# A change to a kernel

A Trainium2 kernel in raw Bass. Each change is traced through the code before it is run; then its result is given, and at the end why.

## The inputs

From the reference program:

~~~python
D_MODEL = 1024
BATCH = 1
SEQ = 1024
DEPTH = 1
DEC_BATCH = 1
DEC_SEQ = 64
PAST_LEN = 1024
CHUNK = 64
Q_BLOCK = 128
MIX_WIDTH = D_MODEL // 2
H_A = 4
DV_A = MIX_WIDTH // H_A
DK_A = DV_A // 2
QK_A = H_A * DK_A
GATE_RANK = 16
GATE_TAU = 16.0
H_B = 8
DH_B = MIX_WIDTH // H_B
N_BRANCH = 2
N_GROUPS = 4
EXPERTS_PER_GROUP = 8
N_EXPERTS = N_GROUPS * EXPERTS_PER_GROUP
TOP_K = 2
D_EXPERT = D_MODEL // 2
MOE_BLOCK = 128
RMS_EPS = 1e-6
SPLIT_POINTS = (QK_A, 2 * QK_A, 2 * QK_A + MIX_WIDTH, 2 * QK_A + 2 * MIX_WIDTH,
                2 * QK_A + 2 * MIX_WIDTH + GATE_RANK, 2 * QK_A + 3 * MIX_WIDTH + GATE_RANK,
                2 * QK_A + 4 * MIX_WIDTH + GATE_RANK, 2 * QK_A + 5 * MIX_WIDTH + GATE_RANK)
IN_WIDTH = 2 * QK_A + 5 * MIX_WIDTH + GATE_RANK + N_BRANCH * D_MODEL
kernel_name = 'gla_stickbreak_hmoe_stream_step'
_drawn_inputs = setup_inputs
def setup_inputs(seed: int = 0) -> dict:
    key = jax.random.key(seed)
    ks = jax.random.split(key, 24)
    f32 = jnp.float32
    def nrm(k, shape, scale):
        return jax.random.normal(k, shape, f32) * scale
    return {
        'x_prompt': nrm(ks[0], (BATCH, SEQ, D_MODEL), 1.0),
        'x_sample': nrm(ks[1], (DEC_BATCH, DEC_SEQ, D_MODEL), 1.0),
        'state_gla': nrm(ks[2], (DEPTH, DEC_BATCH, H_A, DK_A, DV_A), 0.5),
        'cache_sb_k': nrm(ks[3], (DEPTH, DEC_BATCH, PAST_LEN, H_B, DH_B), 1.0),
        'cache_sb_v': nrm(ks[4], (DEPTH, DEC_BATCH, PAST_LEN, H_B, DH_B), 1.0),
        'norm_mix_gain': 1.0 + nrm(ks[5], (DEPTH, D_MODEL), 0.02),
        'w_in': nrm(ks[6], (DEPTH, D_MODEL, IN_WIDTH), D_MODEL ** -0.5),
        'w_gla_gate_up': nrm(ks[7], (DEPTH, GATE_RANK, QK_A), GATE_RANK ** -0.5),
        'b_gla_gate': nrm(ks[8], (DEPTH, QK_A), 0.02),
        'gla_norm_gain': 1.0 + nrm(ks[9], (DEPTH, DV_A), 0.02),
        'w_branch': nrm(ks[10], (DEPTH, N_BRANCH, MIX_WIDTH, D_MODEL), MIX_WIDTH ** -0.5),
        'w_out': nrm(ks[11], (DEPTH, D_MODEL, D_MODEL), D_MODEL ** -0.5),
        'norm_ffn_gain': 1.0 + nrm(ks[12], (DEPTH, D_MODEL), 0.02),
        'w_router_group': nrm(ks[13], (DEPTH, D_MODEL, N_GROUPS), D_MODEL ** -0.5),
        'b_router_group': nrm(ks[14], (DEPTH, N_GROUPS), 0.01),
        'w_router_expert': nrm(ks[15], (DEPTH, D_MODEL, N_EXPERTS), D_MODEL ** -0.5),
        'b_router_expert': nrm(ks[16], (DEPTH, N_EXPERTS), 0.01),
        'w_exp_gate': nrm(ks[17], (DEPTH, N_EXPERTS, D_MODEL, D_EXPERT), D_MODEL ** -0.5),
        'w_exp_up': nrm(ks[18], (DEPTH, N_EXPERTS, D_MODEL, D_EXPERT), D_MODEL ** -0.5),
        'w_exp_down': nrm(ks[19], (DEPTH, N_EXPERTS, D_EXPERT, D_MODEL), D_EXPERT ** -0.5),
        'norm_final_gain': 1.0 + nrm(ks[20], (D_MODEL,), 0.02),
    }
def setup_inputs(seed=0):
    import zlib
    import numpy as np
    out = dict(_drawn_inputs(seed))
    spreads = {}
    factors = {'b_gla_gate': 6.45,
     'b_router_group': 4.42,
     'b_router_expert': 3.395,
     'norm_final_gain': 25.504,
     'gla_norm_gain': 3.158,
     'cache_sb_k': 2.791}
    for name, (base, spread) in spreads.items():
        noise = np.random.default_rng([zlib.crc32(name.encode()), seed]).standard_normal(out[name].shape)
        drawn = base * np.exp(spread * noise) if base else spread * noise
        out[name] = __import__('jax').numpy.asarray(drawn.astype(out[name].dtype))
    for name, factor in factors.items():
        out[name] = (out[name] * factor).astype(out[name].dtype)
    return out
~~~

## The kernel

This version passes the check below. Parts that the changes do not touch are left out, as marked.

~~~python
from contextlib import ExitStack
import numpy as np
import concourse.bass as bass
from concourse import mybir
P = 128
D = 1024
SEQ, DEC, PAST = 1024, 64, 1024
TILES = (SEQ + DEC + P - 1) // P
PROMPT_TILES = SEQ // P
ROWS = TILES * P
SAMPLE = TILES - 1
KD = D // P
MIX = D // 2
H_A, DV = 4, 128
DK = 64
QK = H_A * DK
H_B, DH = 8, 64
PAIRS = H_B // 2
RANK = 16
GATE_TAU = 16.0
GROUPS, PER_GROUP, EXPERTS = 4, 8, 32
# ... lines 22 to 24 left out
N = 512
# ... lines 26 to 30 left out
ASSIGNED = 2 * (SEQ + DEC)
BLOCKS = EXPERTS + ASSIGNED // P
# ... lines 33 to 53 left out
    def __init__(self, engine, sem, start=0):
        self.engine, self.sem, self.start, self.count = engine, sem, start, 0
    def link(self, ins):
        self.mark(ins)
        self.wait()
# ... lines 59 to 66 left out
    for _ in range(count):
# ... lines 68 to 99 left out
def mix_in(nc, s, io):
    SLICES, STAGES, BANKS = 12, 3, 2
# ... lines 102 to 109 left out
    SPREAD = [(b, b * N, min(N, WIDTH - b * N)) for b in range((WIDTH + N - 1) // N)]
    LATE = 3
    UNITS_PAIR = 15
# ... lines 113 to 131 left out
    pe_steps, now, turn_of, prep_turn, turns = [], 0.0, {}, {}, 0
# ... lines 133 to 165 left out
    for u in range(PAIRS * UNITS_PAIR + 2):
        pair, local = divmod(u, UNITS_PAIR)
        upto = to_place * sum(shares[:u + 1]) // sum(shares)
# ... lines 169 to 185 left out
    for b, _, _ in SPREAD:
# ... lines 187 to 189 left out
    for b, _, _ in SPREAD:
# ... lines 191 to 229 left out
    for pair in range(PAIRS):
        before = (pair - 1) * UNITS_PAIR
# ... lines 232 to 235 left out
    for piece in range(8):
# ... lines 237 to 239 left out
    for b, _, _ in SPREAD:
# ... lines 241 to 245 left out
    for t in range(TILES):
        turn_at, mix_at = ended["gla_turn", t], ended["mix", t]
        before = ended["mix", t - 1] if t else ended["ends",] + 4.0
# ... lines 249 to 258 left out
    with ExitStack() as ctx:
        sb = lambda name, shape, dt=F32: ctx.enter_context(nc.sbuf_tensor(name, shape, dt))
        sem = semaphores(nc, ctx)
        ht_hi = sb("ht_hi", [P, KD, ROWS], F32R)
        ht_lo = sb("ht_lo", [P, KD, SEQ], F32R)
        w_hi = sb("w_hi", [P, SLICES, N], F32R)
        w_at = (nc.sbuf_base + 31) // 32 * 32
        sb("w_room", [P, SLICES, N])
        w_raw = nc.alloc_sbuf_tensor_at("w_raw", [P, SLICES, N], F32, offset=w_at)
        w_lo = nc.alloc_sbuf_tensor_at("w_lo", [P, SLICES, N], F32R, offset=w_at)
# ... lines 269 to 271 left out
        gate_up = sb("gate_up", [RANK, QK])
# ... lines 273 to 276 left out
        def place(name, shape, dt=F32, at=None):
            nonlocal taken
            at = taken if at is None else at
            size = 1
            for n in shape[1:]:
                size *= n
            taken = at + (size + 7) // 8 * 8
            assert taken <= room
            return nc.alloc_sbuf_tensor_at(name, shape, dt, offset=room_at + 4 * at)
# ... lines 286 to 311 left out
        p_bank = ctx.enter_context(nc.psum_tensor("p_bank", [P, BANKS, N], F32))
# ... lines 313 to 328 left out
        prepped, qk_high, turned, moved = sem("prepped"), sem("qk_high"), sem("turned_b"), sem("moved")
# ... lines 330 to 387 left out
        def load_values(sp, pair, part):
            cols = slice(pair * P, (pair + 1) * P)
# ... lines 390 to 400 left out
        def _(sp):
# ... lines 402 to 425 left out
            for _, kind, *what in sp_steps:
# ... lines 427 to 437 left out
                else:
# ... lines 439 to 477 left out
                    elif kind == "state_out":
                        (t,) = what
                        j, out = (1, io["gla_sample"]) if t == SAMPLE else (0, io["gla_prompt"])
                        rows = out.rearrange("a b h k v -> (a b h) k v")
# ... lines 482 to 496 left out
        def slice_high(act, n):
            act.wait_ge(w_loaded[n % SLICES], 16 * (n // SLICES + 1))
            cols = slice_columns(n)
# ... lines 500 to 505 left out
        def _(act):
# ... lines 507 to 527 left out
            for _, kind, *what in act_steps:
# ... lines 529 to 551 left out
                elif kind == "decay":
                    (b,) = what
                    _, at, width = SPREAD[b]
# ... lines 555 to 558 left out
                elif kind == "ln":
                    (b,) = what
                    _, at, width = SPREAD[b]
# ... lines 562 to 567 left out
                elif kind == "grow":
                    (b,) = what
                    _, at, width = SPREAD[b]
# ... lines 571 to 574 left out
                elif kind == "turned":
# ... lines 576 to 582 left out
                    for v in range(2):
                        rows = slice(v * DK, (v + 1) * DK)
# ... lines 585 to 642 left out
        def _(dve):
# ... lines 644 to 672 left out
            for _, kind, *what in dve_steps:
# ... lines 674 to 695 left out
                elif kind == "bias":
                    (b,) = what
                    _, at, width = SPREAD[b]
# ... lines 699 to 702 left out
                elif kind == "log":
                    (b,) = what
                    _, at, width = SPREAD[b]
# ... lines 706 to 708 left out
                elif kind == "clamp":
                    (b,) = what
                    _, at, width = SPREAD[b]
# ... lines 712 to 716 left out
                elif kind == "scale":
                    (t,) = what
                    cols = slice(t * QK, (t + 1) * QK)
# ... lines 720 to 770 left out
                else:
                    (m,) = what
                    first, n = prep_tiles(m)
                    cols = slice(first * P, (first + n) * P)
# ... lines 775 to 779 left out
        def _(pool):
# ... lines 781 to 790 left out
            for _, kind, *what in pool_steps:
                if kind == "low":
                    (n,) = what
                    cols = slice_columns(n)
# ... lines 795 to 834 left out
        def multiply(pe, g, k):
# ... lines 836 to 845 left out
            if ORDER[pos] == RANKS and t == 2:
                out, rows = p_bank[:, g % BANKS, 0:P], rows_of(SAMPLE)
                pe.matmul(out, w_hi[:, j, 0:P], ht_hi[:, k, rows], start=(k == 0), stop=False)
                last = pe.matmul(out, w_lo[:, j, 0:P], ht_hi[:, k, rows], start=False, stop=(k == KD - 1))
            elif t == SAMPLE:
                out, rows = p_bank[:, g % BANKS], rows_of(SAMPLE)
                pe.matmul(out, ht_hi[:, k, rows], w_hi[:, j], start=(k == 0), stop=False)
                last = pe.matmul(out, ht_hi[:, k, rows], w_lo[:, j], start=False, stop=(k == KD - 1))
            elif ORDER[pos] == RANKS:
                width = width_of(g)
                out, rows = p_bank[:, g % BANKS, 0:width], slice(t * N, t * N + width)
# ... lines 857 to 859 left out
            else:
                out, rows = p_bank[:, g % BANKS], rows_of(t)
# ... lines 862 to 869 left out
        def _(pe):
# ... lines 871 to 881 left out
            for kind, *what in pe_steps:
# ... lines 883 to 919 left out
                elif kind == "turn":
# ... lines 921 to 923 left out
                    if turn_no >= 2:
                        pe.wait_ge(moved, turn_no - 1)
# ... lines 926 to 929 left out
                elif kind == "gate":
                    (b,) = what
                    _, at, width = SPREAD[b]
                    pe.wait_ge(small_in, 16)
                    pe.wait_ge(evacuated, last_group[ORDER.index(RANKS)] + 1)
                    if b == 0:
                        pe.wait_ge(moved, turns)
# ... lines 937 to 942 left out
                elif kind == "sum":
                    (b,) = what
                    _, at, width = SPREAD[b]
# ... lines 946 to 1006 left out
                else:
# ... lines 1008 to 1016 left out
                    pe.wait_ge(moved, turn_of[u, h] + 1)
                    slot = 0 if i == SAMPLE else i
                    for j in range(n):
                        v = TILES + a + j if i == SAMPLE and a < SAMPLE else a + j
                        last = pe.matmul(o_bank[:, h, slot * DH:(slot + 1) * DH], weight_t[:, h, j * P:(j + 1) * P],
# ... lines 1022 to 1026 left out
def expert_piece(s, io, j, expert):
    return s.expert_raw[:, j], io["w_experts"][bass.ds(expert * (6 * P) + j * P, P), :]
def merge(nc, s, io, sb, sem, banks, link):
    PIECES = 2 * KD
    w_hi = [s.place(nc, f"wm_hi{w}", [P, KD, D], F32R, 2 * w * KD * D) for w in range(2)]
    w_lo = [s.place(nc, f"wm_lo{w}", [P, KD, D], F32R, (2 * w + 1) * KD * D) for w in range(2)]
    w_raw = [s.place(nc, f"wm_raw{w}", [P, KD, D], F32, (2 * w + 1) * KD * D) for w in range(2)]
# ... lines 1034 to 1054 left out
    place, picked = sb("place", [P, EXPERTS]), sb("picked", [P, 2, EXPERTS])
    slot_f = sb("slot_f", [P, 2, 2])
    slot = sb("slot", [P, TILES, 2], I32)
    late_slot, late_f = sb("late_slot", [P, TILES, 2], I32), sb("late_f", [P, TILES, 2])
    late_pick = m_b[:, 0:2 * TILES * EXPERTS].rearrange("p (c e) -> p c e", e=EXPERTS)
    empty = sb("empty", [P, 2 * (BLOCKS + 1)])
# ... lines 1061 to 1068 stand in the diff
    route_out = out[:, N:N + ROUTES]
    route_late = y[:, 0, 0:ROUTES]
    small_in = sem("merge_small_in")
# ... lines 1072 to 1077 left out
    m_turned, m_high, m_low, out_done = sem("m_turned"), sem("m_high"), sem("m_low"), sem("out_done")
    x_done, squared, meaned, rooted, h_done = (sem("x_done"), sem("squared_ffn"), sem("meaned"), sem("rooted_ffn"),
# ... lines 1080 to 1086 left out
    empty_set, table_cleared, scattered, late_scattered, late_ready = (
        sem("empty_set"), sem("table_cleared"), sem("scattered"), sem("late_scattered"), sem("late_ready"))
    def load_tile(sp, t, kind, sample=False):
# ... lines 1090 to 1096 left out
    def feed(sp, t, gates_next=True, o_after=True, output=True, x_next="prompt"):
# ... lines 1098 to 1103 left out
        if output:
            sp.wait_ge(x_done, t)
# ... lines 1106 to 1110 left out
    def sync(sp):
        load_tile(sp, 0, "o")
        for j in range(PIECES):
            src = (io["w_branch"], io["w_out"])[j // KD]
            sp.dma_start(w_raw[j // KD][:, j % KD], src[j % KD * P:(j % KD + 1) * P, :])\
# ... lines 1116 to 1124 left out
        feed(sp, 0, output=False)
        with sp.Fori(1, SAMPLE - 1) as t:
# ... lines 1127 to 1129 left out
        for j in range(6):
            sp.dma_start(*expert_piece(s, io, j, 0)).then_inc(s.first_loaded[j], 16)
        feed(sp, SAMPLE, gates_next=False, o_after=False, x_next="sample")
        feed(sp, SAMPLE + 1, gates_next=False, o_after=False, x_next=None)
    def first_branch(pe, which):
        for k in range(which * KD // 2, (which + 1) * KD // 2):
            first, final = k % 4 == 0, k % 4 == 3
            pe.wait_ge(w_split, k + 1)
            for n in range(D // N):
                cols = slice(n * N, (n + 1) * N)
                pe.matmul(y[:, which, cols], o_hi[:, k], w_hi[0][:, k, cols], start=first, stop=False)
# ... lines 1141 to 1143 left out
    def branch(pe, which):
        for n in range(D // N):
            cols = slice(n * N, (n + 1) * N)
# ... lines 1147 to 1156 left out
    def output_half(pe, n):
        cols = slice(n * N, (n + 1) * N)
# ... lines 1159 to 1177 left out
    def step_pe(pe, t, branches=True, o_next=True, output=True, routes=True, first=False, second=False):
# ... lines 1179 to 1200 left out
        if output:
            if routes:
                pe.wait_ge(logits_read, t - 1)
            output_half(pe, 1).then_inc(out_done, 1)
# ... lines 1205 to 1268 left out
    def scalar(act):
# ... lines 1270 to 1272 left out
        for j in range(PIECES):
# ... lines 1274 to 1276 left out
            if j == KD:
# ... lines 1278 to 1280 left out
                act.activation(o_hi[:], turn[:], ACT.Copy).then_inc(o_high, 1)
            if j == KD + KD // 2:
                act.wait_ge(m_turned, 1)
                act.activation(m_hi[:], turn[:], ACT.Copy).then_inc(m_high, 1)
            act.wait_ge(w_loaded[j], 16)
            act.activation(w_hi[j // KD][:, j % KD], w_raw[j // KD][:, j % KD],
                           ACT.Copy).then_inc(w_high, 1)
# ... lines 1288 to 1294 left out
        act.wait_ge(x_done, TILES)
# ... lines 1296 to 1309 left out
    def choose(dve, t, base):
        chain = Chain(dve, route_chain, base)
# ... lines 1312 to 1330 left out
        dve.tensor_tensor(both[:], hot_rows[:, bass.ds(t * 2, 1)].rearrange("p a e -> p (a e)"),
                          hot_rows[:, bass.ds(t * 2 + 1, 1)].rearrange("p a e -> p (a e)"), ALU.add).then_inc(hot_done, 1)
        return chain.count
    def assign(dve, t, base, counts=y[:, 1, 0:2 * EXPERTS]):
        chain = Chain(dve, place_chain, base)
        dve.wait_ge(counted, t + 1)
        chain.link(dve.tensor_tensor(place[:], counts[:, 0:EXPERTS], s.carry[:], ALU.add))
        dve.tensor_tensor(s.carry[:], s.carry[:], counts[:, EXPERTS:], ALU.add).then_inc(counts_read, 1)
# ... lines 1339 to 1343 left out
        chain.link(dve.scalar_tensor_tensor(slot_f[:, 1], s.number[:, bass.ds(t * 2, 2)], float(P), at, ALU.mult,
                                            ALU.add))
        dve.scalar_tensor_tensor(slot[:, bass.ds(t, 1)].rearrange("p a k -> p (a k)"), slot_f[:, 0],
                                 s.nowhere[:, bass.ds(t, 1)], slot_f[:, 1], ALU.add, ALU.add).then_inc(slots_ready, 1)
        return chain.count
    ROUTE_LINKS, PLACE_LINKS = 21, 5
    def read_logits(dve, t, out=route_out):
        dve.wait_ge(routed, t + 1)
        dve.tensor_tensor(logits[:], out, b_route[:], ALU.add).then_inc(logits_read, 1)
    def mix(dve, t):
        chain = Chain(dve, m_chain, t * 2)
# ... lines 1355 to 1359 left out
        dve.tensor_tensor(m[:], m[:], m_b[:], ALU.add).then_inc(m_done, 1)
    def step_dve(dve, t, branches=True, o_next=True, output=True, routes=True):
# ... lines 1362 to 1367 left out
        if o_next:
            dve.wait_ge(o_high, t + 2)
            dve.tensor_tensor(o_lo[:], turn[:], o_hi[:].bitcast(F32), ALU.subtract).then_inc(o_low, 1)
        if output:
            dve.wait_ge(out_done, t)
            dve.wait_ge(x_in, t * 16)
            dve.wait_ge(x_stored, t * 16)
            dve.tensor_tensor(x_new[:], out[:], x_t[:], ALU.add).then_inc(x_done, 1)
        if branches:
            dve.wait_ge(m_high, t + 1)
            dve.tensor_tensor(m_lo[:], turn[:], m_hi[:].bitcast(F32), ALU.subtract).then_inc(m_low, 1)
        if output:
            dve.wait_ge(squared, t)
            dve.tensor_scalar(stat[:, 1:2], stat[:, 0:1], 1.0 / D, EPS, ALU.mult, ALU.add).then_inc(meaned, 1)
# ... lines 1382 to 1388 left out
    def share(dve, t):
        chain = Chain(dve, share_chain, t * SHARE_LINKS)
# ... lines 1391 to 1393 left out
        chain.link(dve.tensor_reduce(total[:], odds[:, 0], X, ALU.add))
# ... lines 1395 to 1398 left out
    def late(dve):
        chain = Chain(dve, late_chain)
        dve.wait_ge(counts_read, TILES + 1)
        dve.wait_ge(place_chain, TILES * PLACE_LINKS)
        extra, upto, start, zero = (blocks_f[:, j] for j in range(4))
        chain.link(dve.tensor_scalar(blocks_i[:], s.carry[:], float(P - 1), None, ALU.add))
        chain.link(dve.tensor_scalar(blocks_i[:], blocks_i[:], 7, None, ALU.arith_shift_right))
        chain.link(dve.tensor_scalar(extra, blocks_i[:], -1.0, 0.0, ALU.add, ALU.max))
        chain.link(dve.memset(zero, 0.0))
        chain.link(dve.tensor_tensor_scan(upto, extra, zero, zero[:, 0:1], ALU.add, ALU.add))
        chain.link(dve.tensor_tensor(start, upto, extra, ALU.subtract))
        chain.link(dve.tensor_scalar(start, start, float(EXPERTS - 1), float(P), ALU.add, ALU.mult))
# ... lines 1411 to 1413 left out
        chain.link(dve.tensor_reduce(pick, late_pick, X, ALU.add))
        chain.link(dve.tensor_tensor(pick, pick, s.at[:], ALU.add))
# ... lines 1416 to 1431 stand in the diff
            pool.indirect_dma_start(io["slot_table"], bass.IndirectOffsetOnAxis(ap=slots[0:rows, t, j:j + 1], axis=0),
                                    entry[0:rows, t, j], None, bounds_check=SLOTS - 1,
                                    oob_is_err=False).then_inc(done, 16)
    def vector(dve):
        dve.sem_inc(counts_read, 1)
        dve.memset(s.carry[:], 0.0).then_inc(cleared, 1)
        dve.wait_ge(cleared, 1)
        for j in range(PIECES):
            if j == 1:
                dve.wait_ge(o_high, 1)
                dve.tensor_tensor(o_lo[:], turn[:], o_hi[:].bitcast(F32), ALU.subtract).then_inc(o_low, 1)
            if j == KD:
                mix(dve, 0)
                dve.wait_ge(o_high, 2)
                dve.tensor_tensor(o_lo[:], turn[:], o_hi[:].bitcast(F32), ALU.subtract).then_inc(o_low, 1)
            dve.wait_ge(w_high, j + 1)
            dve.tensor_tensor(w_lo[j // KD][:, j % KD], w_raw[j // KD][:, j % KD],
                              w_hi[j // KD][:, j % KD].bitcast(F32), ALU.subtract).then_inc(w_split, 1)
            if j == KD + KD // 2:
                dve.wait_ge(m_high, 1)
                dve.tensor_tensor(m_lo[:], turn[:], m_hi[:].bitcast(F32), ALU.subtract).then_inc(m_low, 1)
        dve.wait_ge(small_in, 48)
        step_dve(dve, 1, routes=False)
        with dve.Fori(2, SAMPLE) as t:
            step_dve(dve, t)
        step_dve(dve, SAMPLE, o_next=False)
        dve.wait_ge(out_done, TILES)
        dve.wait_ge(x_in, 16 * TILES)
        dve.wait_ge(x_stored, 16 * TILES)
        dve.tensor_tensor(x_new[:], out[:], x_t[:], ALU.add).then_inc(x_done, 1)
        dve.wait_ge(squared, TILES)
        dve.tensor_scalar(stat[:, 1:2], stat[:, 0:1], 1.0 / D, EPS, ALU.mult, ALU.add).then_inc(meaned, 1)
# ... lines 1464 to 1476 left out
    def gpsimd(pool):
        pool.memset(empty[:], float(NOWHERE)).then_inc(empty_set, 1)
# ... lines 1479 to 1482 left out
        for t in range(TILES + 1):
# ... lines 1484 to 1489 left out
            if t:
# ... lines 1491 to 1494 left out
                scatter(pool, slot, t - 1, scattered)
    def late_scatter(pool):
        pool.wait_ge(late_ready, 1)
        more = pool.value_load(s.owner[0:1, BLOCKS + 1:BLOCKS + 2])
        with pool.If(more > 0):
# ... lines 1500 to 1502 left out
    link.late, link.late_scatter, link.late_ready = late, late_scatter, late_ready
    link.x_stored, link.h_stored, link.scattered = x_stored, h_stored, scattered
    link.x_done, link.h_done, link.hot_done, link.b_done, link.out_done, link.squared = (
        x_done, h_done, hot_done, b_done, out_done, squared)
    link.gain, link.m, link.m_b, link.h_new, link.unread = gain, m, m_b, h_new, unread
    return sync, tensor, scalar, vector, gpsimd
def experts(nc, s, io, sb, sem, banks, link):
    G0, U0, G1, U1, D0, D1 = range(6)
# ... lines 1511 to 1519 stand in the diff
    opened = s.place(nc, "opened", [P, FF], F32, 24 * N + 3 * D)
    hidden = s.place(nc, "hidden", [P, FF], F32, 24 * N + 3 * D + FF)
    x_hi = s.place(nc, "x_hi", [P, KD, P], F32R, 4 * KD * D + 8 * D)
    x_lo = s.place(nc, "x_lo", [P, KD, P], F32R, 4 * KD * D + 9 * D)
    a_hi = s.place(nc, "a_hi", [P, FK, P], F32R, 4 * KD * D + 10 * D)
    a_lo = s.place(nc, "a_lo", [P, FK, P], F32R, 4 * KD * D + 10 * D + FF)
    table, later = sb("table", [EXPERTS, P, 2]), sb("later", [LATER, P, 2])
    frame, share = sb("frame", [P, BLOCKS + 1], I32), sb("share", [P, BLOCKS + 1])
# ... lines 1528 to 1533 left out
    listed_later = banks[:, 7, 2 * EXPERTS:2 * EXPERTS + 2 * LATER].rearrange("p (a e) -> p a e", a=2)
    table_in, table_turned, frame_ready, share_ready = (
        sem("table_in"), sem("table_turned"), sem("frame_ready"), sem("share_ready"))
# ... lines 1537 to 1543 stand in the diff
    gu_used, d_used = sem("gu_used"), sem("d_used")
    gate_open, a_done, a_turned, a_high, a_low = (sem("gate_open"), sem("a_done"), sem("a_turned"), sem("a_high"),
                                                  sem("a_low"))
    y_moved, y_scattered = sem("y_moved"), sem("y_scattered")
    gather_set, scatter_set = sem("gather_set"), sem("scatter_set")
# ... lines 1549 to 1591 stand in the diff
        else:
            pe.wait_ge(gathered, i * 16)
            pe.wait_ge(x_low, i)
# ... lines 1595 to 1601 stand in the diff
            pe.wait_ge(split[j], i + 2)
            for kk in range(HALF):
                k = (j // 2) * HALF + kk
# ... lines 1605 to 1628 stand in the diff
        pe.wait_ge(a_done, i + 1)
        pe.wait_ge(a_low, i)
        for k in range(FK):
            last = pe.transpose(turn_a[:, k], hidden[:, k * P:(k + 1) * P], s.ident[:])
        last.then_inc(a_turned, 1)
    def tensor(pe):
        pe.sem_inc(gu_used, 4)
        pe.sem_inc(d_used, 2)
        pe.wait_ge(link.x_done, TILES)
        pe.wait_ge(table_in, 16)
        for a in range(2):
            pe.transpose(listed[:, a], table[:, :, a], s.ident[0:EXPERTS, 0:EXPERTS]).then_inc(table_turned, 1)
# ... lines 1641 to 1675 stand in the diff
        pool.wait_ge(rows_zeroed, 2)
    link.first_high, link.zero_rows = first_high, zero_rows
    link.x_second, link.x_nat, link.y_out = x_second, x_nat, y_out
    def rows_high(act, i):
        act.wait_ge(x_turned, i + 1)
        act.wait_ge(gu_used, i * 4 + 4)
        act.activation(x_hi[:], turn_x[:], ACT.Copy).then_inc(x_high, 1)
    def open_gate(act, i):
        act.wait_ge(gu_used, i * 4 + 8)
        act.wait_ge(a_done, i)
        act.activation(opened[:], gu[:, 0], ACT.Silu).then_inc(gate_open, 1)
    def hidden_high(act, i):
        act.wait_ge(a_turned, i + 1)
        act.wait_ge(d_used, i * 2 + 2)
        act.activation(a_hi[:], turn_a[:], ACT.Copy).then_inc(a_high, 1)
    def move_y(act, i, first=False, done=None):
        act.wait_ge(d_used, i * 2 + 4)
# ... lines 1693 to 1720 stand in the diff
        act.activation(frame[:, 0:EXPERTS], listed[:, 0], ACT.Copy).then_inc(frame_ready, 1)
# ... lines 1722 to 1743 stand in the diff
        move_y(act, end - 2, done=link.prev_moved)
        hidden_high(act, end - 1)
        for o in range(2, 5):
            link.square_rows(act, o)
        link.square_slots(act, 0)
# ... lines 1749 to 1757 stand in the diff
    def hide(dve, i):
        dve.wait_ge(gate_open, i + 1)
        dve.wait_ge(a_turned, i)
        dve.tensor_tensor(hidden[:], opened[:], gu[:, 1], ALU.mult).then_inc(a_done, 1)
# ... lines 1762 to 1798 stand in the diff
        link.add_prev(dve)
        for o in range(1, 5):
# ... lines 1801 to 1804 left out
        dve.wait_ge(d_used, end * 2 + 2)
# ... lines 1806 to 1810 left out
    def gpsimd(pool):
        last_frame = pool.to_reg(SEQ + DEC - 1)
        def gather_rows(pool, at, rows, done=gathered):
            pool.indirect_dma_start(rows, None, io["h_mid"], bass.IndirectOffsetOnAxis(ap=at, axis=0),
                                    bounds_check=last_frame, oob_is_err=False).then_inc(done, 16)
        def gather(pool, i):
# ... lines 1817 to 1819 left out
            pool.sem_inc(gather_begun, 1)
            gather_rows(pool, gather_at[:], x_nat)
        def scatter_y(pool, i):
# ... lines 1823 to 1825 left out
            pool.sem_inc(scatter_begun, 1)
            pool.indirect_dma_start(io["x_mid"], bass.IndirectOffsetOnAxis(ap=scatter_at[:], axis=0), y_out, None,
                                    bounds_check=last_frame, oob_is_err=False, compute_op=ALU.add).then_inc(y_scattered, 16)
# ... lines 1829 to 1831 left out
        gather_rows(pool, frame[:, 0:1], x_nat, first_gathered)
        gather_rows(pool, frame[:, 1:2], x_second)
        link.late_scatter(pool)
        pool.dma_start(later[:], io["slot_table"][EXPERTS * P:SLOTS, :].rearrange("(b p) a -> b p a", p=P)).then_inc(
# ... lines 1836 to 1839 left out
        end = count_of(pool)
        with pool.Fori(2, end - 2) as i:
# ... lines 1842 to 1845 left out
        pool.wait_ge(y_scattered, end * 16 - 32)
        pool.sem_inc(slots_begun, 1)
# ... lines 1848 to 1854 stand in the diff
    at, at_prompt, at_sample = sb("slot_at", [P, 2], I32), sb("slot_at_prompt", [P, 2], I32), sb("slot_at_sample", [P, 2], I32)
    weight, number, only, shifted = (sb("slot_weight", [P, 2]), sb("slot_number", [P, 2]), sb("slot_only", [P, 2]),
# ... lines 1857 to 1874 left out
    def load_rows(sp, orders):
        for o in orders:
            t, h = ORDER[o], height(o)
            sp.dma_start(rows[o][0:h], io["x_mid"][t * P:t * P + h, :]).then_inc(x_in[o], 16)
    def sync(sp):
        for o, t in enumerate(ORDER):
            sp.wait_ge(normed, o + 1)
            if t == SAMPLE:
                sp.dma_start(io["y_sample"][0], rows[o][0:DEC]).then_inc(sample_rows, 16)
            else:
                sp.dma_start(io["y_prompt"][0, t * P:(t + 1) * P, :], rows[o]).then_inc(prompt_rows, 16)
# ... lines 1886 to 1888 left out
    def square_of(act, order, x, column, h=P):
# ... lines 1890 to 1892 left out
        act.activation(stat[0:h, 1, column:column + 1], stat[0:h, 0, column:column + 1], ACT.Copy, bias=EPS).then_inc(meaned, 1)
    def square_rows(act, o):
        act.wait_ge(x_in[o], 16)
        square_of(act, SQUARES[o], rows[o][0:height(o)], o, height(o))
    def square_slots(act, w):
        act.wait_ge((prev_added, last_added)[w], 1)
        square_of(act, SQUARES[f"slots{w}"], x_slots[w], TILES + w)
    lists = Link()
    def slot_lists(dve, frames, shares):
        chain = lists.chain = Chain(dve, list_chain)
# ... lines 1903 to 1906 left out
    def match_slots(dve, spread_t):
        chain = lists.chain
# ... lines 1909 to 1913 left out
        chain.link(dve.scalar_tensor_tensor(only[:, 0:1], twice[:], float(NOWHERE), number[:, 0:1], ALU.mult, ALU.add))
        dve.tensor_copy(at_prompt[:], only[:]).then_inc(placed, 1)
        chain.link(dve.tensor_scalar(shifted[:], only[:], float(SEQ), float(NOWHERE), ALU.is_lt, ALU.mult))
        chain.link(dve.tensor_tensor(shifted[:], shifted[:], only[:], ALU.add))
        dve.tensor_scalar(at_sample[:], shifted[:], float(SEQ), None, ALU.subtract).then_inc(placed, 1)
# ... lines 1919 to 1928 left out
    def add_prev(dve):
        dve.wait_ge(slots_in[0], 16)
        dve.wait_ge(prev_moved, 1)
        dve.tensor_tensor(x_slots[0], x_slots[0], link.y_out, ALU.add).then_inc(prev_added, 1)
    def add_shared(dve, shared):
        dve.wait_ge(slots_in[1], 16)
        dve.wait_ge(shared_done, 1)
        dve.tensor_tensor(x_slots[1], x_slots[1], shared.rearrange("p k c -> p (k c)"), ALU.add).then_inc(shared_added, 1)
    def add_last(dve, y):
        dve.wait_ge(shared_added, 1)
        dve.scalar_tensor_tensor(x_slots[1], y[:], weight[:, 1:2], x_slots[1], ALU.mult, ALU.add).then_inc(last_added, 1)
    def norm_rows(dve, o):
# ... lines 1941 to 1944 left out
        dve.scalar_tensor_tensor(rows[o][h], rows[o][h], stat[h, 2, o:o + 1], gain[h], ALU.mult, ALU.mult).then_inc(normed, 1)
    def norm_slots(dve, w):
        column = TILES + w
        dve.wait_ge(rooted, SQUARES[f"slots{w}"] + 1)
# ... lines 1949 to 1983 left out
    link.load_rows, link.square_rows, link.square_slots, link.slot_lists = load_rows, square_rows, square_slots, slot_lists
    link.match_slots = match_slots
    link.spread_rows, link.shared_rows, link.prev_moved = spread_rows, shared_rows, prev_moved
    link.add_prev, link.add_shared, link.add_last = add_prev, add_shared, add_last
    link.norm_rows, link.norm_slots = norm_rows, norm_slots
# ... lines 1989 to 1991 left out
def feed_forward(nc, s, io):
    with ExitStack() as ctx:
        sb = lambda name, shape, dt=F32: ctx.enter_context(nc.sbuf_tensor(name, shape, dt))
        sem = semaphores(nc, ctx)
        s.room_at = (nc.sbuf_base + 31) // 32 * 32
        sb("weights_room", [P, 4 * KD * D + 11 * D])
        s.expert_raw = s.place(nc, "we_raw", [P, 6, 4 * N], F32, 0)
        banks = ctx.enter_context(nc.psum_tensor("banks_ffn", [P, 8, N], F32))
        link = Link()
# ... lines 2001 to 2005 left out
        def _(sp):
# ... lines 2007 to 2011 left out
        def _(pe):
# ... lines 2013 to 2015 left out
        def _(act):
# ... lines 2017 to 2019 left out
        def _(dve):
# ... lines 2021 to 2023 left out
        def _(pool):
# ... lines 2025 to 2030 left out
class Shared:
    def __init__(self, nc, ctx):
        sb = lambda name, shape, dt=F32: ctx.enter_context(nc.sbuf_tensor(name, shape, dt))
# ... lines 2034 to 2042 left out
        self.first_loaded = [ctx.enter_context(nc.semaphore(f"we_first_loaded{j}")) for j in range(6)]
        self.owner = sb("owner", [1, BLOCKS + 2], I32)
    def place(self, nc, name, shape, dt, at):
        return nc.alloc_sbuf_tensor_at(name, shape, dt, offset=self.room_at + 4 * at)
def build(nc, ins, outs):
    scratch = {n: nc.dram_tensor(n, shape, dt, kind="Internal").ap() for n, (shape, dt) in SCRATCH.items()}
    io = {**ins, **outs, **scratch}
# ... lines 2050 to 2067 left out
    for which, name in enumerate(("w_exp_gate", "w_exp_up")):
# ... lines 2069 to 2095 left out
~~~

## The check

Each version is built for the chip and then run in the instruction-level simulator with its race detector on. The run must end, and the outputs must be finite and agree with the reference within bounds. A version can fail by a data race, a semaphore race, a deadlock, NaN or inf, wrong values, a read of memory that it has not written, or a refusal by the build. The simulator fills memory that was never written with NaN and refuses most reads of bytes that still belong to an earlier tile.

## Change 1, to the kernel above

~~~diff
--- before.py
+++ after.py
@@ -1061,8 +1061,8 @@
     entry = sb("entry", [P, TILES, 2, 2])
     odds, pair, total = sb("odds", [P, 2, GROUPS]), sb("pair", [P, 2]), sb("total", [P, 1])
     blocks_i, blocks_f = sb("blocks_i", [P, EXPERTS], I32), sb("blocks_f", [P, 4, EXPERTS])
-    behind = m[0:1, 0:(BLOCKS - EXPERTS) * EXPERTS].rearrange("p (b e) -> p b e", e=EXPERTS)
-    owner_f = sb("owner_f", [1, BLOCKS])
+    behind = m[0:1, 0:(BLOCKS + 1 - EXPERTS) * EXPERTS].rearrange("p (b e) -> p b e", e=EXPERTS)
+    owner_f = sb("owner_f", [1, BLOCKS + 1])
     y = banks[:, 0:4].rearrange("p (w b) n -> p w (b n)", w=2)
     turn = banks[:, 4:6].rearrange("p b (k c) -> p (b k) c", c=P)
     out = banks[:, 6:8].rearrange("p b n -> p (b n)")
@@ -1416,16 +1416,16 @@
         early = late_pick[:, 0, 0:2 * TILES]
         chain.link(dve.tensor_scalar(early, s.at[:], float(P), float(NOWHERE), ALU.is_lt, ALU.mult))
         chain.link(dve.tensor_tensor(late_slot[:].rearrange("p t k -> p (t k)"), pick, early, ALU.add))
-        more = BLOCKS - EXPERTS
+        more = BLOCKS + 1 - EXPERTS
         chain.link(dve.tensor_tensor(behind, upto[0:1, :].unsqueeze(1).to_broadcast([1, more, EXPERTS]),
                                      s.iota[0:1, 0:more].unsqueeze(2).to_broadcast([1, more, EXPERTS]), ALU.is_le))
         chain.link(dve.tensor_reduce(owner_f[:, EXPERTS:], behind, X, ALU.add))
         chain.link(dve.tensor_scalar(owner_f[:, EXPERTS:], owner_f[:, EXPERTS:], float(EXPERTS - 1), None, ALU.min))
         chain.link(dve.tensor_copy(owner_f[:, 0:EXPERTS], s.iota[0:1, 0:EXPERTS]))
-        chain.link(dve.tensor_copy(s.owner[:, 0:BLOCKS], owner_f[:]))
-        chain.link(dve.tensor_scalar(s.owner[:, BLOCKS:BLOCKS + 1], upto[0:1, EXPERTS - 1:EXPERTS], float(EXPERTS),
-                                     None, ALU.add))
-        dve.tensor_copy(s.owner[:, BLOCKS + 1:BLOCKS + 2], upto[0:1, EXPERTS - 1:EXPERTS]).then_inc(late_ready, 1)
+        chain.link(dve.tensor_copy(s.owner[:, 0:BLOCKS + 1], owner_f[:]))
+        pairs = s.owner[:, BLOCKS + 1:BLOCKS + 2]
+        chain.link(dve.tensor_scalar(pairs, upto[0:1, EXPERTS - 1:EXPERTS], 1.0, None, ALU.add))
+        dve.tensor_scalar(pairs, pairs, 1, None, ALU.arith_shift_right).then_inc(late_ready, 1)
     def scatter(pool, slots, t, done):
         rows = DEC if t == SAMPLE else P
         for j in range(2):
@@ -1511,9 +1511,10 @@
     HALF = KD // 2
     FK = FF // P
     LATER = BLOCKS + 1 - EXPERTS
-    w_raw = s.expert_raw
+    ODD_AT = 2 * KD * D + 24 * N
     w_hi = s.place(nc, "we_hi", [P, 6, 4 * N], F32R, 2 * KD * D)
-    w_lo = s.place(nc, "we_lo", [P, 6, 4 * N], F32R, 2 * KD * D + 24 * N)
+    w_raw = (s.expert_raw, s.place(nc, "we_raw_odd", [P, 6, 4 * N], F32, ODD_AT))
+    w_lo = (s.place(nc, "we_lo", [P, 6, 4 * N], F32R, 0), s.place(nc, "we_lo_odd", [P, 6, 4 * N], F32R, ODD_AT))
     x_nat = s.place(nc, "x_nat", [P, D], F32, 24 * N)[:]
     y_out = s.place(nc, "y_out", [P, D], F32, 24 * N + D)[:]
     x_second = s.place(nc, "x_second", [P, D], F32, 24 * N + 2 * D)[:]
@@ -1537,7 +1538,7 @@
     later_in, later_turned, later_frame, later_share = (
         sem("later_in"), sem("later_turned"), sem("later_frame"), sem("later_share"))
     rows_zeroed = sem("rows_zeroed")
-    loaded = [sem(f"we_loaded{j}") for j in range(6)]
+    loaded = (s.first_loaded, [sem(f"we_loaded_odd{j}") for j in range(6)])
     high = [sem(f"we_high{j}") for j in range(6)]
     split = [sem(f"we_split{j}") for j in range(6)]
     first_gathered, gathered, x_turned, x_high, x_low = sem("first_gathered"), sem("gathered"), sem("x_turned"), sem("x_high"), sem("x_low")
@@ -1549,43 +1550,42 @@
     gather_begun, scatter_begun, rows_begun, slots_begun = sem("gather_begun"), sem("scatter_begun"), sem("rows_begun"), sem("slots_begun")
     def count_of(engine):
         engine.wait_ge(link.late_ready, 1)
-        return engine.value_load(s.owner[0:1, BLOCKS + 1:BLOCKS + 2], min_val=0, max_val=BLOCKS - EXPERTS) + EXPERTS
-    def load_piece(sp, j, b, expert, piece=None):
-        sp.wait_ge(split[j], b + 1)
-        _, source = expert_piece(s, io, j if piece is None else piece, expert)
-        sp.dma_start(w_raw[:, j], source).then_inc(loaded[j], 16)
+        pairs = engine.value_load(s.owner[0:1, BLOCKS + 1:BLOCKS + 2], min_val=0, max_val=(BLOCKS + 1 - EXPERTS) // 2)
+        return pairs * 2 + EXPERTS
+    def load_piece(sp, j, odd, expert):
+        _, source = expert_piece(s, io, j, expert)
+        sp.dma_start(w_raw[odd][:, j], source).then_inc(loaded[odd][j], 16)
+    def load_gates(sp, b, odd, expert):
+        for j in (G0, U0, G1, U1):
+            sp.wait_ge(gu_used, b * 4 + (j - 3))
+            load_piece(sp, j, odd, expert)
+    def load_downs(sp, b, odd, expert):
+        for j in (D0, D1):
+            sp.wait_ge(d_used, b * 2 + (j - 5))
+            load_piece(sp, j, odd, expert)
     def owner_of(sp, b):
         return sp.value_load(s.owner[0:1, bass.ds(b, 1)], min_val=0, max_val=EXPERTS - 1)
     def sync(sp):
+        sp.wait_ge(link.out_done, TILES)
+        sp.wait_ge(link.x_done, TILES)
+        for j in range(6):
+            load_piece(sp, j, 1, 1)
         sp.wait_ge(link.scattered, 16 * 2 * TILES)
         sp.dma_start(table[:], io["slot_table"][0:EXPERTS * P, :].rearrange("(b p) a -> b p a", p=P)).then_inc(table_in, 16)
-        sp.wait_ge(first_gathered, 16)
-        sp.wait_ge(gathered, 16)
-        for b in (1, 2):
-            for j in (G0, U0, G1, U1):
-                load_piece(sp, j, b, b)
+        load_gates(sp, 2, 0, 2)
+        load_gates(sp, 3, 1, 3)
+        load_downs(sp, 2, 0, 2)
         end = count_of(sp)
-        with sp.Fori(1, end - 2) as i:
-            now, later = owner_of(sp, i), owner_of(sp, i + 2)
-            for j, b, expert in ((D0, i, now), (D1, i, now), (G0, i + 2, later), (U0, i + 2, later),
-                                 (G1, i + 2, later), (U1, i + 2, later)):
-                load_piece(sp, j, b, expert)
-        expert = owner_of(sp, end - 2)
-        for j in (D0, D1):
-            load_piece(sp, j, end - 2, expert)
-        expert = owner_of(sp, end - 1)
-        for j, piece in ((G0, D0), (U0, D1)):
-            load_piece(sp, j, end, expert, piece)
-        for j in (G1, U1):
-            sp.wait_ge(split[j], end + 1)
+        with sp.Fori(4, end, 2) as i:
+            for b, odd in ((i, 0), (i + 1, 1)):
+                load_gates(sp, b, odd, owner_of(sp, b))
+                load_downs(sp, b - 1, 1 - odd, owner_of(sp, b - 1))
+        load_downs(sp, end - 1, 1, owner_of(sp, end - 1))
+        sp.wait_ge(gu_used, end * 4)
         sp.sem_inc(rows_begun, 1)
         sp.wait_ge(y_scattered, end * 16 - 32)
         sp.sem_inc(rows_begun, 1)
-        link.load_rows(sp, range(5))
-        for j in (D0, D1):
-            sp.wait_ge(split[j], end)
-        sp.sem_inc(rows_begun, 1)
-        link.load_rows(sp, range(5, TILES))
+        link.load_rows(sp, range(TILES))
     def turn_rows(pe, i, rows=x_nat, first=False):
         if first:
             pe.wait_ge(first_gathered, 16)
@@ -1595,7 +1595,7 @@
         for k in range(KD):
             last = pe.transpose(turn_x[:, k], rows[:, k * P:(k + 1) * P], s.ident[:])
         last.then_inc(x_turned, 1)
-    def gate_up(pe, i, rows_next=x_nat):
+    def gate_up(pe, i, odd, rows_next=x_nat):
         pe.wait_ge(x_low, i + 1)
         pe.wait_ge(a_done, i)
         for j in (G0, U0, G1, U1):
@@ -1605,24 +1605,24 @@
                 cols = slice(kk * FF, (kk + 1) * FF)
                 out = gu[:, j % 2]
                 pe.matmul(out, x_hi[:, k], w_hi[:, j, cols], start=(k == 0), stop=False)
-                pe.matmul(out, x_hi[:, k], w_lo[:, j, cols], start=False, stop=False)
+                pe.matmul(out, x_hi[:, k], w_lo[odd][:, j, cols], start=False, stop=False)
                 last = pe.matmul(out, x_lo[:, k], w_hi[:, j, cols], start=False, stop=(k == KD - 1))
             last.then_inc(gu_used, 1)
             if j == U0 and rows_next is not None:
                 turn_rows(pe, i + 1, rows_next)
-    def down(pe, i, slots=(D0, D1), ahead=0, moved=True):
+    def down(pe, i, odd, last_block=False):
         pe.wait_ge(a_low, i + 1)
-        if moved:
+        if not last_block:
             pe.wait_ge(y_moved, i + 1)
-        for half, j in enumerate(slots):
-            pe.wait_ge(split[j], i + 2 + ahead)
+        for half, j in enumerate((G0, U0) if last_block else (D0, D1)):
+            pe.wait_ge(split[j], i + (3 if last_block else 2))
             for kk in range(2):
                 k = half * 2 + kk
                 for n in range(2):
                     cols = slice(kk * D + n * N, kk * D + (n + 1) * N)
                     out = y[:, n * N:(n + 1) * N]
                     pe.matmul(out, a_hi[:, k], w_hi[:, j, cols], start=(k == 0), stop=False)
-                    pe.matmul(out, a_hi[:, k], w_lo[:, j, cols], start=False, stop=False)
+                    pe.matmul(out, a_hi[:, k], w_lo[odd][:, D0 + half, cols], start=False, stop=False)
                     last = pe.matmul(out, a_lo[:, k], w_hi[:, j, cols], start=False, stop=(k == FK - 1))
             last.then_inc(d_used, 1)
     def turn_hidden(pe, i):
@@ -1641,35 +1641,43 @@
         keep_awake(pe, s, link.unread, 30)
         turn_rows(pe, 0, first=True)
         keep_awake(pe, s, link.unread, 14)
-        gate_up(pe, 0, x_second)
+        gate_up(pe, 0, 0, x_second)
         turn_hidden(pe, 0)
-        gate_up(pe, 1)
+        gate_up(pe, 1, 1)
         pe.wait_ge(later_in, 16)
         for a in range(2):
             pe.transpose(listed_later[:, a], later[:, :, a], s.ident[0:LATER, 0:LATER]).then_inc(later_turned, 1)
-        down(pe, 0)
+        down(pe, 0, 0)
         turn_hidden(pe, 1)
         end = count_of(pe)
-        with pe.Fori(2, end - 1) as i:
-            gate_up(pe, i)
-            down(pe, i - 1)
-            turn_hidden(pe, i)
-        gate_up(pe, end - 1, rows_next=None)
+        with pe.Fori(2, end - 2, 2) as i:
+            for b, odd in ((i, 0), (i + 1, 1)):
+                gate_up(pe, b, odd)
+                down(pe, b - 1, 1 - odd)
+                turn_hidden(pe, b)
+        gate_up(pe, end - 2, 0)
+        down(pe, end - 3, 1)
+        turn_hidden(pe, end - 2)
+        gate_up(pe, end - 1, 1, rows_next=None)
         link.spread_rows(pe, banks[:, 7, 0:P])
-        down(pe, end - 2)
+        down(pe, end - 2, 0)
         turn_hidden(pe, end - 1)
         link.shared_rows(pe, y_out, turn_x)
-        down(pe, end - 1, (G0, U0), 1, moved=False)
-    def high_part(act, j, b):
-        act.wait_ge(loaded[j], b * 16)
+        down(pe, end - 1, 1, last_block=True)
+    def high_part(act, j, b, odd):
+        act.wait_ge(loaded[odd][j], b * 8 + (16 - 8 * odd))
         if j < D0:
             act.wait_ge(gu_used, b * 4 + (j + 1))
         else:
             act.wait_ge(d_used, b * 2 + (j - D0 + 1))
-        act.activation(w_hi[:, j], w_raw[:, j], ACT.Copy).then_inc(high[j], 1)
+        act.activation(w_hi[:, j], w_raw[odd][:, j], ACT.Copy).then_inc(high[j], 1)
+    def last_high(act, j, slot, end):
+        act.wait_ge(loaded[1][j], end * 8)
+        act.wait_ge(gu_used, end * 4 + (slot + 1))
+        act.activation(w_hi[:, slot], w_raw[1][:, j], ACT.Copy).then_inc(high[slot], 1)
     def first_high(act, j):
         act.wait_ge(s.first_loaded[j], 16)
-        act.activation(w_hi[:, j], w_raw[:, j], ACT.Copy).then_inc(high[j], 1)
+        act.activation(w_hi[:, j], w_raw[0][:, j], ACT.Copy).then_inc(high[j], 1)
     def zero_rows(pool):
         pool.memset(x_nat, 0.0).then_inc(rows_zeroed, 1)
         pool.memset(x_second, 0.0).then_inc(rows_zeroed, 1)
@@ -1693,28 +1701,28 @@
         if not first:
             act.wait_ge(y_scattered, i * 16)
         act.activation(y_out, y[:], ACT.Copy, scale=share[:, bass.ds(i, 1)]).then_inc(done or y_moved, 1)
-    def block_act(act, i, before=True, y_before=True, first_y=False, more=True, first_down=False):
+    def block_act(act, i, odd, before=True, y_before=True, first_y=False, more=True, first_down=False):
         if before:
             hidden_high(act, i - 1)
             if first_down:
                 first_high(act, D1)
             else:
-                high_part(act, D1, i - 1)
+                high_part(act, D1, i - 1, 1 - odd)
         if more:
-            high_part(act, G0, i + 1)
+            high_part(act, G0, i + 1, 1 - odd)
         if y_before:
             move_y(act, i - 2, first_y)
         if more:
-            high_part(act, U0, i + 1)
-            high_part(act, G1, i + 1)
+            high_part(act, U0, i + 1, 1 - odd)
+            high_part(act, G1, i + 1, 1 - odd)
         open_gate(act, i)
         if more:
             rows_high(act, i + 1)
-            high_part(act, U1, i + 1)
+            high_part(act, U1, i + 1, 1 - odd)
         if not before:
             first_high(act, D0)
         else:
-            high_part(act, D0, i)
+            high_part(act, D0, i, odd)
     def scalar(act):
         act.sem_inc(y_moved, 1)
         act.wait_ge(table_turned, 2)
@@ -1722,22 +1730,23 @@
         act.activation(share[:, 0:EXPERTS], listed[:, 1], ACT.Copy).then_inc(share_ready, 1)
         act.wait_ge(link.x_stored, 16 + 16 * TILES)
         rows_high(act, 0)
-        block_act(act, 0, before=False, y_before=False)
-        block_act(act, 1, y_before=False, first_down=True)
+        block_act(act, 0, 0, before=False, y_before=False)
+        block_act(act, 1, 1, y_before=False, first_down=True)
         act.wait_ge(later_turned, 2)
         act.activation(frame[:, EXPERTS:], listed_later[:, 0], ACT.Copy).then_inc(later_frame, 1)
         act.activation(share[:, EXPERTS:], listed_later[:, 1], ACT.Copy).then_inc(later_share, 1)
         act.wait_ge(share_ready, 1)
         act.wait_ge(later_share, 1)
-        block_act(act, 2, first_y=True)
+        block_act(act, 2, 0, first_y=True)
         end = count_of(act)
-        with act.Fori(3, end - 1) as i:
-            block_act(act, i)
+        with act.Fori(3, end - 1, 2) as i:
+            for b, odd in ((i, 1), (i + 1, 0)):
+                block_act(act, b, odd)
         hidden_high(act, end - 2)
         move_y(act, end - 3)
-        high_part(act, D1, end - 2)
-        high_part(act, G0, end)
-        high_part(act, U0, end)
+        high_part(act, D1, end - 2, 0)
+        last_high(act, D0, G0, end)
+        last_high(act, D1, U0, end)
         open_gate(act, end - 1)
         for o in range(2):
             link.square_rows(act, o)
@@ -1749,9 +1758,11 @@
         for o in range(5, TILES):
             link.square_rows(act, o)
         link.square_slots(act, 1)
-    def low_part(dve, j, b):
-        dve.wait_ge(high[j], b + 1)
-        dve.tensor_tensor(w_lo[:, j], w_raw[:, j], w_hi[:, j].bitcast(F32), ALU.subtract).then_inc(split[j], 1)
+    def low_part(dve, j, b, odd, slot=None):
+        slot = j if slot is None else slot
+        dve.wait_ge(high[slot], b + 1)
+        dve.tensor_tensor(w_lo[odd][:, j], w_raw[odd][:, j], w_hi[:, slot].bitcast(F32),
+                          ALU.subtract).then_inc(split[slot], 1)
     def rows_low(dve, i):
         dve.wait_ge(x_high, i + 1)
         dve.tensor_tensor(x_lo[:], turn_x[:], x_hi[:].bitcast(F32), ALU.subtract).then_inc(x_low, 1)
@@ -1762,37 +1773,37 @@
     def hidden_low(dve, i):
         dve.wait_ge(a_high, i + 1)
         dve.tensor_tensor(a_lo[:], turn_a[:], a_hi[:].bitcast(F32), ALU.subtract).then_inc(a_low, 1)
-    def block_dve(dve, i, before=True, more=True):
+    def block_dve(dve, i, odd, before=True, more=True):
         if before:
             hidden_low(dve, i - 1)
             for j in (D0, D1):
-                low_part(dve, j, i - 1)
+                low_part(dve, j, i - 1, 1 - odd)
         if more:
             for j in (G0, U0, G1):
-                low_part(dve, j, i + 1)
+                low_part(dve, j, i + 1, 1 - odd)
         hide(dve, i)
         if more:
             rows_low(dve, i + 1)
-            low_part(dve, U1, i + 1)
+            low_part(dve, U1, i + 1, 1 - odd)
     def vector(dve):
         for j in range(6):
             dve.sem_inc(split[j], 1)
-        low_part(dve, G0, 0)
-        for j in (U0, G1, U1):
-            low_part(dve, j, 0)
+        for j in (G0, U0, G1, U1):
+            low_part(dve, j, 0, 0)
         rows_low(dve, 0)
         link.late(dve)
-        block_dve(dve, 0, before=False)
+        block_dve(dve, 0, 0, before=False)
         end = count_of(dve)
-        with dve.Fori(1, end - 1) as i:
-            block_dve(dve, i)
+        with dve.Fori(1, end - 1, 2) as i:
+            for b, odd in ((i, 1), (i + 1, 0)):
+                block_dve(dve, b, odd)
         hidden_low(dve, end - 2)
-        low_part(dve, D0, end - 2)
-        low_part(dve, D1, end - 2)
-        low_part(dve, G0, end)
+        low_part(dve, D0, end - 2, 0)
+        low_part(dve, D1, end - 2, 0)
+        low_part(dve, D0, end, 1, G0)
         link.slot_lists(dve, frame[:, bass.ds(end - 2, 2)], share[:, bass.ds(end - 2, 2)])
         hide(dve, end - 1)
-        low_part(dve, U0, end)
+        low_part(dve, D1, end, 1, U0)
         link.match_slots(dve, banks[:, 7, 0:P])
         link.norm_rows(dve, 0)
         hidden_low(dve, end - 1)
@@ -1848,7 +1859,7 @@
     return sync, tensor, scalar, vector, gpsimd
 def final(nc, s, io, sb, sem, link):
     ORDER = (SAMPLE, *range(SAMPLE))
-    rows = [link.x_second] + [s.place(nc, f"x_final{o}", [P, D], F32, 8 * N + (o - 1) * D)[:] for o in range(1, TILES)]
+    rows = [link.x_second] + [s.place(nc, f"x_final{o}", [P, D], F32, (o - 1) * D)[:] for o in range(1, TILES)]
     x_slots, out_slots = [link.m_b[:], link.x_nat], [link.h_new[:], link.y_out]
     square, gain = link.m, link.gain
     stat = sb("stat_final", [P, 3, TILES + 2])
~~~

### Trace

1. Hunks in order.
 - `behind` and `owner_f` grow by one block.
 - `late`: `more` becomes 18, the owners fill indices 0..49, and index 50 holds pairs of extra blocks.
 - `experts` layout: `w_raw` and `w_lo` become two buffers, each pair sharing bytes (offset 0 and `ODD_AT`).
 - `loaded` becomes `(s.first_loaded, we_loaded_odd*)`.
 - `count_of`, `load_piece`, `load_gates`, `load_downs` and `sync` are rewritten; the last sync waits on `split` go.
 - `gate_up` and `down` take `odd`; the PE loop steps by 2.
 - `high_part`, `block_act`, `low_part` and `block_dve` take the parity; `last_high` and `first_high` fix it at 1 and 0.
 - ACT and DVE loops step by 2.
 - `final`: rows 1..8 move to `(o - 1) * D`.

2. Sizes. BLOCKS = 32 + 2176/128 = 49, so `more` = 18. `behind` needs 576 words of `m`, which by its use against 1024-wide `m_b` has 1024. `s.owner` has BLOCKS + 2 = 51 entries: 0..49 owners, 50 the pair count. `owner_f` has 50, so the copy shapes agree. `frame` and `share` have 50 columns and LATER is 18, so block 49 has a column.

3. Pair count. `pairs` = (extra + 1) >> 1, on an int32 tile. Is the arithmetic shift legal with an integer immediate on its own output? `blocks_i` is shifted by 7 in the same form, and `chain.link` puts a wait between the add and the shift. Extra is at most 17, pairs at most 9, so `max_val` = 9 holds. `end` = 32..50, always even. `late_scatter` tests `more > 0`, and pairs > 0 exactly when extra > 0. When extra is odd, one block has no slots; its table rows were covered by the former 18-row `later` load, and unoccupied slots are the NOWHERE kind that every partly filled block already has. The gather and scatter bounds checks drop them.

4. Space in words. `we_raw` 0..12288; x_nat, y_out, x_second 12288..15360; opened and hidden 15360..16384; `w_hi` 16384..28672; odd buffer 28672..40960; x_hi from 40960; the room ends at 44032. No overlap inside the experts phase except the intended raw/lo pairs. DVE writes `w_lo[odd][:, j]` in place over `w_raw[odd][:, j]`, same offsets and element size, one element read and then written at its own place. The destination is named F32R, as the matmul operand needs.

5. Does ACT finish reading raw before DVE overwrites it? `low_part` waits `high[slot] >= b + 1`, incremented by the very activation that reads raw. Closed.

6. Gate reload. Block b reuses the bytes of block b-2. `gu_used` starts at 4; piece j of block b-2 brings it to 4 + 4(b-2) + j + 1 = 4b + j - 3. The code waits `b * 4 + (j - 3)`. For b = 2, G0: 5, exactly after the first piece of block 0. PE passed `split[j]` before those matmuls, so DVE and ACT accesses are also ordered.

7. Down reload. `d_used` starts at 2; piece j of block b-2 gives 2 + 2(b-2) + (j - 3) = 2b + j - 5, the awaited value. For b = 2: 3 and 4, block 0's downs.

8. Load counts. Even b: `b * 8 + 16`, so b = 0 gives 16 and b = 2 gives 32. Odd b: `b * 8 + 8`, so 1 gives 16 and 3 gives 32. Can two DMAs in flight share a semaphore? The next load of the same parity and piece waits for a PE piece that needed the previous one, so each full 16 arrives first. The Trainium skill's DMA page asks for one semaphore per in-flight slot; this meets it. `first_loaded` gets its first 16 in `merge`, and the second only after `gu_used` or `d_used` moved.

9. Sync order, first trips. It loads all of block 1, then gates 2, gates 3, downs 2. Gates 3 needs `gu_used` 9..12 (block 1 gates); downs 2 needs block 0 downs. PE runs gate_up 0, gate_up 1, down 0, which need only blocks 0 and 1. Trip i = 4: gates 4 need block 2 gates, downs 3 need block 1 downs, gates 5 need block 3 gates, downs 4 need block 2 downs. PE order is gate_up 2, down 1, gate_up 3, down 2. No circular wait. With end = 32 the last trip is i = 30: gates 30, downs 29, gates 31, downs 30; then downs 31.

10. PE loop `Fori(2, end - 2, 2)`: for 32, i = 2..28, blocks 2..29; then 30 as even and 31 as odd. `down(end - 3, 1)` is block 29, odd. ACT loop from 3 to end-3 handles 3..30; `high_part(act, G0, i + 1, 1 - odd)` reaches 31 with parity 1. DVE loop handles 1..30. Each parity agrees with its block.

11. The last downs. `last_high` waits `loaded[1][j] >= end * 8`; block end-1 gives (end-1)*8 + 8. It waits `gu_used >= end * 4 + slot + 1`, the point where PE has finished `w_hi[:, slot]` of block end-1. `high[G0]` then is end + 1, and `low_part(..., end, 1, G0)` waits end + 1. `split[G0]` is 1 + end + 1 = end + 2, and `down` waits i + 3 = end + 2. It reads `w_hi[:, G0]` with `w_lo[1][:, D0 + half]`, written by that low part. Correct half for half.

12. Could the final downs' load hang? `load_downs(end - 1, 1)` needs 2end-3 and 2end-2, met by `down(end - 3)`. PE issues that before `gate_up(end - 1)`. Closed.

13. Final rows 1..8 occupy 0..8192, the four even gate pieces. Their last readers are in `gate_up(end - 2, 0)`, finished at `gu_used` = 4(end-2) + 8 = 4end, which sync awaits. Even downs sit at 8192..12288 and odd ones at 28672 upward, so `down(end - 2)` and `down(end - 1)` are untouched; this also replaces the removed `split` waits. `rows[0]` is x_second, last read by the transposes in `gate_up(0)`. The `y_scattered` wait of end*16-32 stays before the x_mid loads. `rows_begun` now gets two increments instead of three; no printed wait uses it, though lines are left out.

14. The early block-1 load writes 28672..40960 while `merge` may still be working. Words 28672..32768 are the upper half of `wm_lo1`, whose last matmul reader is the last `output_half`; `out_done >= TILES` covers it. What `merge` places at 32768..40960 is left out. `x_done >= TILES` covers x_t. If a split copy of the normed rows lay there, its router matmul would be unordered. The former `low_part` calls wrote the gate part of this region only after merge's DVE work, so they do not prove the earlier moment safe. ACT awaits `x_stored` before `rows_high` writes x_hi at 40960, which suggests x_new lies above the odd buffer. No printed line shows a conflict; this stays the residual risk.

15. The removed sync waits on `first_gathered` and `gathered` guarded no bytes that the new loads write: x_nat and x_second are at 12288..15360, outside both buffers. `table` still waits `scattered`.

16. Weighing: counts, parities, loop ends and tail pieces all close. The riskiest new access is the block-1 DMA into the odd buffer, closed for the printed tenant by `sp.wait_ge(link.out_done, TILES)` and, for x_t, by `x_done`. The hidden tenants at 32768..40960 leave a data race as the likeliest failure. Forecast: the version passes.

Verdict before the run: it passes the check (chance of passing: 73 in 100).

### Result

The version passed the check. It also gave the right result on a Trainium2 chip.

## Why change 1 passed

A near version failed with a semaphore race:

~~~text
SemaphoreRace: SP (I-8183) increments semaphore 177:we_loaded0 from 32 to 48 and is not ordered after Activation (I-10101)'s wait for it >= 32, which can be met by SP (I-8175) (incremented it to 32) and also by this update: on hardware the wait may pass after either.
~~~

From that version to this one:

~~~diff
--- before.py
+++ after.py
@@ -1539,5 +1539,5 @@
         sem("later_in"), sem("later_turned"), sem("later_frame"), sem("later_share"))
     rows_zeroed = sem("rows_zeroed")
-    loaded = [sem(f"we_loaded{j}") for j in range(6)]
+    loaded = (s.first_loaded, [sem(f"we_loaded_odd{j}") for j in range(6)])
     high = [sem(f"we_high{j}") for j in range(6)]
     split = [sem(f"we_split{j}") for j in range(6)]
@@ -1555,5 +1555,5 @@
     def load_piece(sp, j, odd, expert):
         _, source = expert_piece(s, io, j, expert)
-        sp.dma_start(w_raw[odd][:, j], source).then_inc(loaded[j], 16)
+        sp.dma_start(w_raw[odd][:, j], source).then_inc(loaded[odd][j], 16)
     def load_gates(sp, b, odd, expert):
         for j in (G0, U0, G1, U1):
@@ -1666,5 +1666,5 @@
         down(pe, end - 1, 1, last_block=True)
     def high_part(act, j, b, odd):
-        act.wait_ge(loaded[j], b * 16)
+        act.wait_ge(loaded[odd][j], b * 8 + (16 - 8 * odd))
         if j < D0:
             act.wait_ge(gu_used, b * 4 + (j + 1))
@@ -1673,5 +1673,5 @@
         act.activation(w_hi[:, j], w_raw[odd][:, j], ACT.Copy).then_inc(high[j], 1)
     def last_high(act, j, slot, end):
-        act.wait_ge(loaded[j], end * 16 - 16)
+        act.wait_ge(loaded[1][j], end * 8)
         act.wait_ge(gu_used, end * 4 + (slot + 1))
         act.activation(w_hi[:, slot], w_raw[1][:, j], ACT.Copy).then_inc(high[slot], 1)
~~~

The place that could most easily break is the load count, because sync now loads two blocks ahead. Piece G0 of block 3 waits only `sp.wait_ge(gu_used, b * 4 + (j - 3))`, which is 9, so block 1's G0 matmuls. Nothing there waits for ACT to have passed its wait for block 2's load, or for that load to have completed.

In the near version both parities incremented one `loaded[j]`. Blocks 1, 2 and 3 took `we_loaded0` to 16, 32 and 48, and ACT waited `b * 16`, so 32 for block 2. The message names this: the SP increment from 32 to 48 (I-8183) is not ordered after Activation's wait for 32 (I-10101).

The passing version has `loaded = (s.first_loaded, [sem(f"we_loaded_odd{j}") for j in range(6)])` and `act.wait_ge(loaded[odd][j], b * 8 + (16 - 8 * odd))`. Block 2's G0 takes the even semaphore to 32. The next increment on it is block 4's, behind `gu_used` 13, so block 2's G0 matmuls. Those need `split`, which needs `high`, which ACT raises after that very wait.

The rule comes from the message. The DMA page says the same: one semaphore per in-flight slot, since a later DMA's partial increments can fill an earlier count.

The trace in hindsight. The forecast was right. Step 8 decided it: it asked whether two DMAs in flight share a semaphore and closed it by the PE piece between same-parity loads, which is the near version's fault. Steps 6 and 7 supply the counts it needs.



Step 16 ranked the early block-1 DMA as the riskiest access, not the split of the load semaphores. Step 14 rested partly on a guess about what `merge` places at words 32768 to 40960, since those lines are left out. The race detector found no conflict there in the simulator. The chip run gave the right result, which does not prove every ordering. Step 13 also left `rows_begun` open because lines are omitted; the run ended, so no wait on it hung.

To carry over. When a change lets loads run a second block ahead, check for each completion semaphore that the next increment is ordered after the consumer's wait for the previous one, or after the increments which that wait counts. If it is ordered only after an older block's use, give each buffer its own semaphore and recount the wait values per parity.
